# A change to a kernel

A Trainium2 kernel in raw Bass. Each change is traced through the code before it is run; then its result is given, and at the end why.

## The inputs

From the reference program:

~~~python
D_MODEL = 1024
BATCH = 1
SEQ = 256
DEPTH = 1
D_MIX = D_MODEL
D_CONV = D_MIX // 2
CONV_GROUPS = 8
D_GLA = D_MIX - D_CONV
GLA_HEADS = 4
HEAD_V = D_GLA // GLA_HEADS
HEAD_K = HEAD_V // 2
D_GLA_K = GLA_HEADS * HEAD_K
GATE_RANK = 16
GATE_NORMALIZER = 16.0
CHUNK = 64
D_FF = 2816
CONV_WIDTH = 3
EPS = 1e-6
SPLIT_SIZES = (D_CONV, D_CONV, D_CONV,
               D_GLA_K, D_GLA_K, D_GLA, D_GLA,
               GATE_RANK, GATE_RANK)
D_IN = sum(SPLIT_SIZES)
QBLK = 128
P_DIM = 256
MLA_HEADS = 8
Q_LORA = 256
KV_LORA = 128
NOPE_D = 64
ROPE_D = 32
V_D = 64
ROPE_THETA = 10000.0
ML_HEADS = 4
ML_HD = 128
ML_W = ML_HEADS * ML_HD
CONV_K = 4
MIX_W = MLA_HEADS * V_D + ML_W
IN_W = Q_LORA + KV_LORA + ROPE_D + ML_W + ML_W + ML_HEADS + ML_HEADS
N_GROUPS = 4
EXPERTS_PER_GROUP = 8
N_EXPERTS = N_GROUPS * EXPERTS_PER_GROUP
TOP_K = 2
D_EXPERT = 256
MOE_BLK = 128
_drawn_inputs = setup_inputs
def setup_inputs(seed=0):
    out = dict(first_inputs(seed))
    for name, value in second_inputs(seed + 1).items():
        if name != "x":
            out[name + "_2"] = value
    return out
def setup_inputs(seed=0):
    import zlib
    import numpy as np
    out = dict(_drawn_inputs(seed))
    spreads = {}
    factors = {'gate_bias_fwd': 2.871,
     'gate_bias_bwd': 2.804,
     'q_norm_g_2': 8.0,
     'kv_norm_g_2': 7.984,
     'conv_b_2': 3.882,
     'b_igate_2': 64.0,
     'mh_norm_g_2': 13.791,
     'ml_skip_2': 24.863,
     'b_router_group_2': 64.0,
     'b_router_expert_2': 42.057,
     'norm_ple_g_2': 64.0,
     'norm_ffn_g_2': 6.189}
    for name, (base, spread) in spreads.items():
        noise = np.random.default_rng([zlib.crc32(name.encode()), seed]).standard_normal(out[name].shape)
        drawn = base * np.exp(spread * noise) if base else spread * noise
        out[name] = jnp.asarray(drawn.astype(out[name].dtype))
    for name, factor in factors.items():
        out[name] = (out[name] * factor).astype(out[name].dtype)
    return out
~~~

## The kernel

This version passes the check below. Parts that the changes do not touch are left out, as marked.

~~~python
from contextlib import ExitStack
import numpy as np
import concourse.bass as bass
from concourse import mybir
F32 = mybir.dt.float32
F32R = mybir.dt.float32r
BF16 = mybir.dt.bfloat16
I32 = mybir.dt.int32
ALU = mybir.AluOpType
ACT = mybir.ActivationFunctionType
AX = mybir.AxisListType.X
P = 128
SEQ = 256
TB = SEQ // P
D = 1024
KD = D // P
# ... lines 17 to 19 left out
CH = 64
# ... lines 21 to 35 left out
COLS = 4
CAP = P // COLS
# ... lines 38 to 42 left out
UNIT = 4096
SLOTS = 6
# ... lines 45 to 47 left out
ROWS = (("norm_mix_pre", 8), ("norm_ffn_pre", 8), ("conv_a", 12), ("gate_bias_fwd", 2), ("gate_bias_bwd", 2),
        ("gla_head_norm", 1), ("norm_mix_g_2", 8), ("q_norm_g_2", 2), ("kv_norm_g_2", 1), ("conv_w_2", 16),
        ("conv_b_2", 4), ("mh_norm_g_2", 4), ("ml_skip_2", 4), ("norm_ffn_g_2", 8), ("norm_ple_g_2", 8))
def build(nc, a, out):
    with ExitStack() as ctx:
# ... lines 53 to 72 stand in the diff
            "dve_route": (("hmn_ready", 8), ("ym_ready", 2), ("rt_clear", 2), ("pT_ready", 1), ("gsub_ready", 1),
                          ("msub_ready", 1), ("sel_ready", 1)),
        }
        shared = {}
        for group, steps in STEPS.items():
            base = 0
# ... lines 79 to 81 left out
        def at(name, n):
            return n + shared[name][1] if name in shared else n
        def sig(name):
            name = shared[name][0] if name in shared else name
            if name not in sems:
                sems[name] = ctx.enter_context(nc.semaphore(name))
            return sems[name]
        def sb(name, shape, dt=F32):
# ... lines 90 to 100 stand in the diff
        ones = sb("ones", [P, P])
        zb = sb("zb", [P, 512], BF16)
        mask2 = sb("mask2", [P, 2, P])
        epsc = sb("epsc", [P, 1])
        prow = sb("prow", [P, P])
        par = sb("par", [P, P])
        stat = sb("stat", [P, 64])
        small = sb("small", [P, 48])
        cw = sb("cw", [P, 132])[:]
        arena_at = -(-nc.sbuf_base // 32) * 32
        NAR = 19072 - (arena_at // 4 + 19072) % 8
        arena = sb("arena", [P, NAR])
# ... lines 113 to 121 stand in the diff
            col[name] = NROW
            NROW += n
        off = [0]
# ... lines 125 to 129 left out
        def v3(t, a_):
            return t.rearrange("p (a b) -> p a b", a=a_)
        def v4(t, a_, b_):
            return t.rearrange("p (a b c) -> p a b c", a=a_, b=b_)
        yT = hT
        gbT = v3(take(1024), 4)
        mT = v3(take(4 * 258), 4)
        gcT = v3(take(1024), 4)
        cv = gcT
# ... lines 139 to 141 left out
        sgo = v3(take(1024), 4)
        zz = v3(take(1024), 2)
        t1 = v3(take(1024), 2)
        la = v3(take(1024), 2)
# ... lines 146 to 151 stand in the diff
        on = tmp
        tmpP = v4(take(512), 2, 2)
        S_st = v4(take(6 * 256), 6, 2)
        tot = v3(take(16), 2)
        dec = v3(take(16), 2)
        wlr = v3(take(48 * KD), KD)
# ... lines 158 to 165 stand in the diff
        wr = v3(take(288), KD)
        brt = take(36)
# ... lines 168 to 185 left out
        off[0] = FRONT
# ... lines 187 to 197 left out
        off[0] = KEEP
# ... lines 199 to 207 left out
        off[0] = KEEP + UNIT
# ... lines 209 to 213 left out
        off[0] = KEEP + 2 * UNIT
# ... lines 215 to 219 left out
        off[0] = FRONT
# ... lines 221 to 236 left out
        off[0] = ROUTE
# ... lines 238 to 279 left out
        def par_c(name, i, n=1):
            c = col[name] + i
            return par[:, c:c + n]
        w_in = a["w_in"][0].rearrange("(k p) n -> p k n", p=P)
        w_out = a["w_out"][0].rearrange("(k p) n -> p k n", p=P)
        w_up = a["w_up"][0].rearrange("(k p) n -> p k n", p=P)
# ... lines 286 to 292 stand in the diff
        wA = W[:, 5 * UNIT:6 * UNIT][:, 0:KD * 416].rearrange("p (k n) -> p k n", k=KD)
        PAN = [W[:, s * UNIT:(s + 1) * UNIT].rearrange("p (k n) -> p k n", k=KD) for s in range(SLOTS)]
        uq = W[:, 2 * UNIT:2 * UNIT + 1536].rearrange("p (k n) -> p k n", k=2)
        ukv = W[:, 2 * UNIT + 1536:2 * UNIT + 2560]
        wm = W[:, 3 * UNIT:3 * UNIT + 1536].rearrange("p (m h e) -> p m h e", m=3, h=M_HEADS)
# ... lines 298 to 308 stand in the diff
        @block.sync
        def _(sp):
            for b in range(TB):
                sp.dma_start(x_tok[:, b, :], a["x"][0, b * P:(b + 1) * P, :]).then_inc(sig("x_landed"), 16)
            sp.dma_start(wlr, a["w_lr"]).then_inc(sig("wlr_landed"), 16)
# ... lines 314 to 342 stand in the diff
                             (wr[:, :, 0:N_GRP], a["w_router_group_2"][0].rearrange("(k p) n -> p k n", p=P)),
                             (wr[:, :, N_GRP:36], a["w_router_expert_2"][0].rearrange("(k p) n -> p k n", p=P)),
                             (brt[:, 0:N_GRP], a["b_router_group_2"][0:1, :].broadcast_to([P, N_GRP])),
                             (brt[:, N_GRP:36], a["b_router_expert_2"][0:1, :].broadcast_to([P, N_EXP])),
# ... lines 347 to 350 left out
                sp.dma_start(dst, src).then_inc(sig("small_landed"), 16)
# ... lines 352 to 400 left out
        def _(pool):
# ... lines 402 to 418 left out
            pool.affine_select(out=mask2[:, :, 0:CH], in_=mask2[:, :, 0:CH], compare_op=ALU.is_ge, fill=0.0,
                               base=CH - 1, pattern=[[0, 2], [0, CH]], channel_multiplier=-1).then_inc(sig("mask_cut"), 1)
            pool.affine_select(out=mask2[:, :, CH:P], in_=mask2[:, :, CH:P], compare_op=ALU.is_ge, fill=0.0,
                               base=-CH, pattern=[[0, 2], [0, CH]], channel_multiplier=1).then_inc(sig("mask_cut"), 1)
# ... lines 423 to 467 left out
        def _(act):
            def link(ins, count=[0]):
                count[0] += 1
                ins.then_inc(sig("act_chain"), 1)
# ... lines 472 to 478 stand in the diff
                        act.wait_ge(sig("x_landed"), 32)
                    else:
                        act.wait_ge(sig("x_ready"), 2 * (r - 1) + b + 1)
                    link(act.activation(junk[:], x_tok[:, b, :], ACT.Square, scale=D ** -0.5,
# ... lines 483 to 485 left out
                    act.activation(stat[:, 4 * r + 2 + b:4 * r + 3 + b], stat[:, 4 * r + b:4 * r + b + 1], ACT.Sqrt,
                                   bias=epsc[:]).then_inc(sig("std_ready"), 1)
            def post_norm(r):
                for b in range(TB):
                    act.wait_ge(sig("y_done"), 2 * r + b + 1)
                    c = 40 + 4 * r + b
                    link(act.activation(junk[:], ps[:, 4 + 2 * b:6 + 2 * b, :], ACT.Square, scale=D ** -0.5,
                                        accum_out=stat[:, c:c + 1]))
                    act.activation(stat[:, c + 2:c + 3], stat[:, c:c + 1], ACT.Sqrt,
                                   bias=epsc[:]).then_inc(sig("ystd_ready"), 1)
# ... lines 496 to 503 stand in the diff
            link(act.activation(t1, zz, ACT.Abs))
            link(act.activation(t1, t1, ACT.Exp, scale=-1.0))
# ... lines 506 to 511 stand in the diff
            act.wait_ge(sig("cum_ready"), at("cum_ready", 1))
            act.activation(E1, cum, ACT.Exp, scale=1.0 / 16).then_inc(sig("exp_ready"), 1)
            act.activation(E2, cum, ACT.Exp, scale=-1.0 / 16).then_inc(sig("exp_ready"), 1)
# ... lines 515 to 536 stand in the diff
            norm(1)
            for j in range(4):
                b, h = divmod(j, 2)
                act.wait_ge(sig("hT_ready"), 4 + j + 1)
                o = (slice(None), slice(4 * h, 4 * h + 4), slice(b * P, b * P + P))
                act.copy(hT_hl[0][o], hT[o]).then_inc(sig("hT_high"), 1)
            def split_up(p, q, h):
                act.wait_ge(sig(f"up_landed{q}"), h * 32 + 32)
                for c in range(4):
                    if not (isinstance(p, int) and p == 0):
                        act.wait_ge(sig("up_used"), p * 4 + c - 3)
                    act.copy(w_up_hl[0][:, c], U[q][:, :, c // 2, (c % 2) * P:(c % 2 + 1) * P]).then_inc(sig("up_high"), 1)
            def conv_mlp(p, q, h, more=True):
# ... lines 550 to 555 left out
                for g, c in ((0, cgt[q]), (1, cvt[q])):
                    for i in range(2):
                        w = cwp[q][:, 6 * g + 3 * i + 1:6 * g + 3 * i + 2]
                        act.activation(c[:, i, :], ps[:, 2 * q + g, 256 * i:256 * i + 256], ACT.Copy,
                                       scale=w).then_inc(sig("centre_done"), 1)
                act.wait_ge(sig(f"down_landed{q}"), h * 16 + 16)
                for i in range(2):
                    if not (isinstance(p, int) and p == 0):
                        act.wait_ge(sig("down_used"), p * 2 + i)
                    act.copy(w_dn_hl[0][:, i], DN[q][:, i]).then_inc(sig("down_high"), 1)
                act.wait_ge(sig("tap_done"), p * 8 + 9)
                act.activation(gact[q], cgt[q], ACT.Silu).then_inc(sig("gact_ready"), 1)
                act.wait_ge(sig("uact_ready"), p + 2)
                act.copy(uact_hl[0][:, q], uact[q]).then_inc(sig("uact_high"), 1)
# ... lines 570 to 676 left out
            for b in range(TB):
# ... lines 678 to 683 left out
                for half in range(2):
                    act.wait_ge(sig("xo_ready"), 2 * b + half + 1)
                    o = (slice(None), b, slice(512 * half, 512 * half + 512))
                    act.activation(junk[:, 512 * half:512 * half + 512], x_tok[o], ACT.Square, scale=D ** -0.5,
                                   accum_out=small[:, 34 + 2 * b + half:35 + 2 * b + half]).then_inc(sig("xsq_ready"), 1)
                act.wait_ge(sig("ms_ready"), b + 1)
                act.activation(stat[:, 22 + b:23 + b], small[:, 38 + b:39 + b], ACT.Sqrt,
                               bias=epsc[:]).then_inc(sig("fstd_ready"), 1)
        @block.vector
        def _(dve):
            def link(ins, count=[0]):
                count[0] += 1
                ins.then_inc(sig("dve_chain"), 1)
                dve.wait_ge(sig("dve_chain"), count[0])
# ... lines 698 to 703 left out
            def norm(r, gain):
# ... lines 705 to 710 left out
                for j in range(4):
                    b, h = divmod(j, 2)
                    dve.wait_ge(sig("hT_done"), 4 * r + j + 1)
                    dve.tensor_tensor(hT[:, 4 * h:4 * h + 4, b * P:(b + 1) * P],
                                      ps[:, h, :].rearrange("p (k t) -> p k t", k=4),
                                      par_c(gain, 4 * h, 4).unsqueeze(2).broadcast_to([P, 4, P]),
                                      ALU.mult).then_inc(sig("hT_ready"), 1)
            def post_norm(r):
                dve.wait_ge(sig("gbc_landed"), 16 * (r + 1))
                for b in range(TB):
                    c = 42 + 4 * r + b
                    dve.wait_ge(sig("ystd_ready"), 2 * r + b + 1)
                    link(dve.reciprocal(stat[:, c:c + 1], stat[:, c:c + 1]))
                    link(dve.scalar_tensor_tensor(hn[:, b, :], ps[:, 4 + 2 * b:6 + 2 * b, :].rearrange("p a b -> p (a b)"),
# ... lines 725 to 730 stand in the diff
                                  par_c(name, 0, 2).unsqueeze(2).broadcast_to([P, 2, SEQ]), ALU.add).then_inc(sig("z_ready"), 1)
            dve.wait_ge(sig("z_ready"), at("z_ready", 2))
            dve.wait_ge(sig("ln_ready"), at("ln_ready", 1))
            link(dve.scalar_tensor_tensor(la, zz, 0.0, t1, ALU.min, ALU.subtract))
# ... lines 735 to 740 left out
            dve.tensor_tensor(v3(tmp[:, 0, :], 8), totf[:, 0:8].unsqueeze(2).broadcast_to([P, 8, CH]),
                              v3(cum[:, 0, :], 8), ALU.subtract).then_inc(sig("rest_half"), 1)
            link(dve.tensor_tensor(tmp[:, 1, :], cum[:, 1, :], la[:, 1, :], ALU.subtract))
            dve.tensor_tensor(v3(cum[:, 1, :], 8), totf[:, 8:16].unsqueeze(2).broadcast_to([P, 8, CH]),
# ... lines 745 to 787 stand in the diff
                for d in range(2):
                    bank, o = KV_AT[d][k]
                    kv = v3(ps[:, bank, o:o + 256], 2)
                    if k == 0:
                        ins = dve.tensor_copy(S_st[:, 3 * d], kv)
                        link(ins)
                        continue
                    c = (k, 3 - k)[d]
                    for j in range(2):
# ... lines 797 to 815 stand in the diff
                b, h = divmod(j, 2)
                o = (slice(None), slice(4 * h, 4 * h + 4), slice(b * P, b * P + P))
                dve.wait_ge(sig("hT_high"), j + 1)
                dve.tensor_tensor(hT_hl[1][o], hT[o], hT_hl[0][o].bitcast(F32), ALU.subtract).then_inc(sig("hT_low"), 1)
            def split_up(p, q):
                for c in range(4):
                    dve.wait_ge(sig("up_high"), p * 4 + c + 1)
                    dve.tensor_tensor(w_up_hl[1][:, c], U[q][:, :, c // 2, (c % 2) * P:(c % 2 + 1) * P],
                                      w_up_hl[0][:, c].bitcast(F32), ALU.subtract).then_inc(sig("up_low"), 1)
            def conv_mlp(p, q, h, more=True):
# ... lines 826 to 843 left out
                for i in range(2):
                    dve.wait_ge(sig("down_high"), p * 2 + i + 1)
                    dve.tensor_tensor(w_dn_hl[1][:, i], DN[q][:, i], w_dn_hl[0][:, i].bitcast(F32),
                                      ALU.subtract).then_inc(sig("down_low"), 1)
# ... lines 848 to 854 left out
            dve.sem_inc(sig("tap_done"), 1)
            dve.sem_inc(sig("uact_ready"), 1)
# ... lines 857 to 1085 left out
            def dve_step(n, g, r):
# ... lines 1087 to 1091 left out
                scale = stat[:, 14:16].unsqueeze(2).broadcast_to([P, 2, COLS * CAP])
# ... lines 1093 to 1108 left out
            for g in range(NGRP8):
                if g == NGRP8 - 1:
                    for q in range(4):
                        b, half = divmod(q, 2)
# ... lines 1113 to 1124 left out
            for b in range(TB):
                dve.wait_ge(sig("std_ready"), 2 * 4 + b + 1)
                dve.reciprocal(stat[:, 18 + b:19 + b], stat[:, 18 + b:19 + b]).then_inc(sig("rple_ready"), 1)
            dve.wait_ge(sig("pw_ready"), 4)
            for b in range(TB):
                for half in range(2):
                    dve.wait_ge(sig("sgate_ready"), 2 * b + half + 1)
# ... lines 1132 to 1137 left out
                dve.wait_ge(sig("gbc_landed"), 48)
# ... lines 1139 to 1144 left out
        def _(pe):
# ... lines 1146 to 1152 left out
            def norm(r):
                for j in range(4):
                    b, h = divmod(j, 2)
                    pe.wait_ge(sig("hn_ready"), 2 * r + b + 1)
                    if j >= 2:
                        pe.wait_ge(sig("hT_ready"), 4 * r + j - 1)
                    for k in range(4):
# ... lines 1160 to 1172 stand in the diff
            pe.wait_ge(sig("wlr_landed"), 16)
# ... lines 1174 to 1180 stand in the diff
            for d in range(2):
                for j in range(2):
                    last = pe.matmul(ps[:, 4 + d, 256 * j:256 * j + 256], gup[32 * d:32 * d + RANK, j * P:(j + 1) * P], lr[32 * d:32 * d + RANK, :],
# ... lines 1184 to 1214 stand in the diff
                        c = 256 * j + b * P
                        last = pe.matmul(ps[:, (5, 6, 7, 2)[g], 256 * j + P * d:256 * j + P * d + P],
                                         k_in[r:r + 64, d, c:c + P], q_in[r:r + 64, d, c:c + P], start=True, stop=True)
                last.then_inc(sig("scores_done"), 1)
            pe.wait_ge(sig("qk_ready"), at("qk_ready", 6))
            for b in range(TB):
                for d in range(2):
                    for j in range(2):
# ... lines 1223 to 1230 stand in the diff
                    b, r = c // 2, 64 * (c % 2)
                    bank, o = KV_AT[d][k]
                    for j in range(2):
                        for hh in range(2):
                            last = pe.matmul(ps[64 * hh:64 * hh + 64, bank, o + P * j:o + P * j + P],
                                             kot[r:r + 64, b, d, j, 64 * hh:64 * hh + 64],
# ... lines 1237 to 1250 stand in the diff
                        k = (c - 1, 2 - c)[d]
                        if k < 0:
                            continue
                        for h in range(HEADS):
                            j, hh = divmod(h, 2)
                            o = 256 * b + P * j
                            last = pe.matmul(ps[r:r + 64, 6 + hh, o:o + P],
                                             q_in[64 * hh:64 * hh + 64, d, 256 * j + c * CH:256 * j + (c + 1) * CH],
# ... lines 1259 to 1291 stand in the diff
                for c in range(4):
                    pe.wait_ge(sig("up_low"), p * 4 + c + 1)
                    o = ps[:, 2 * q + c // 2, 256 * (c % 2):256 * (c % 2) + 256]
                    for k in range(KD):
# ... lines 1296 to 1306 left out
            pe.sem_inc(sig("down_used"), 1)
# ... lines 1308 to 1316 left out
            for b in range(TB):
# ... lines 1318 to 1321 left out
                last.then_inc(sig("y_done"), 1)
            pe.wait_ge(sig("y_done"), 4)
            pe.sem_inc(sig("mlp_done"), 2)
# ... lines 1325 to 1660 left out
~~~

## The check

Each version is built for the chip and then run in the instruction-level simulator with its race detector on. The run must end, and the outputs must be finite and agree with the reference within bounds. A version can fail by a data race, a semaphore race, a deadlock, NaN or inf, wrong values, a read of memory that it has not written, or a refusal by the build. The simulator fills memory that was never written with NaN and refuses most reads of bytes that still belong to an earlier tile.

## Change 1, to the kernel above

~~~diff
--- before.py
+++ after.py
@@ -53,20 +53,20 @@
         sems = {}
         STEPS = {
             "pe_mix1": (("lr_done", 1), ("q_done", 1), ("pre_done", 2), ("k_done", 1), ("v_done", 2), ("gc_done", 2),
-                        ("gv_done", 2), ("gb_done", 2), ("go_done", 2), ("scores_done", 4), ("kot_done", 2),
-                        ("kv_done", 3), ("o_done", 2), ("onT_done", 2)),
+                        ("scores_done", 4), ("kot_done", 2), ("gv_done", 2), ("kv_done", 3), ("gb_done", 2),
+                        ("o_done", 2), ("go_done", 2), ("onT_done", 2)),
             "pe_mix2": (("icol_done", 1), ("c_done", 2), ("if_done", 1), ("kr_done", 1), ("xm_done", 2), ("cT_done", 2),
                         ("z2_done", 2), ("qa_done", 4), ("ka_done", 4), ("v2_done", 2), ("gT_done", 1), ("negM_done", 2),
                         ("mq_done", 2), ("mk_done", 2), ("mv_done", 2)),
             "pe_route": (("hmT_done", 2), ("y2_done", 2), ("logits_done", 1), ("pT_done", 1), ("rank_done", 1)),
             "act_mix1": (("lr_ready", 1), ("q_ready", 1), ("ln_ready", 1), ("k_ready", 1), ("v_ready", 2),
-                         ("exp_ready", 4), ("gc_ready", 2), ("gb_ready", 2), ("sgo_ready", 2), ("kot_ready", 2),
-                         ("osq_ready", 1), ("ostd_ready", 1)),
+                         ("exp_ready", 4), ("gc_ready", 2), ("kot_ready", 2), ("gb_ready", 2),
+                         ("osq_ready", 1), ("ostd_ready", 1), ("sgo_ready", 2)),
             "act_mix2": (("cstd_ready", 1), ("gln_ready", 1), ("cs_ready", 2), ("xm_ready", 2), ("sz_ready", 2),
                          ("xc_ready", 4), ("qn_ready", 4), ("kn_ready", 4), ("v2_ready", 2), ("floor_ready", 1),
                          ("mq_ready", 2), ("mk_ready", 2), ("mv_ready", 2), ("wexp_ready", 4)),
-            "dve_mix1": (("z_ready", 2), ("rest_half", 1), ("cum_ready", 1), ("qk_ready", 6), ("m_ready", 2),
-                         ("conv_a", 9), ("ya_ready", 1), ("PT_ready", 4), ("oms_ready", 1), ("on_ready", 2),
+            "dve_mix1": (("z_ready", 2), ("rest_half", 1), ("cum_ready", 1), ("qk_ready", 6), ("PT_ready", 4),
+                         ("m_ready", 2), ("conv_a", 9), ("ya_ready", 1), ("oms_ready", 1), ("on_ready", 2),
                          ("yb_ready", 2)),
             "dve_mix2": (("icol_ready", 1), ("cn_ready", 4), ("gz_ready", 2), ("cT_ready", 2), ("gates_ready", 1),
                          ("conv2_done", 4), ("kr_ready", 1), ("qr_ready", 4), ("ucol_ready", 1)),
@@ -90,11 +90,13 @@
             return ctx.enter_context(nc.sbuf_tensor(name, shape, dt))
         ps = ctx.enter_context(nc.psum_tensor("ps", [P, 8, 512], F32))
         x_tok = sb("x_tok", [P, TB, D])
+        hh_at = -(-nc.sbuf_base // 32) * 32
         hh = sb("hh", [P, 2 * TB * D])
         hn = hh[:, 0:TB * D].rearrange("p (b d) -> p b d", b=TB)
         hT = hh[:, TB * D:2 * TB * D].rearrange("p (k t) -> p k t", k=KD)
-        W_at = nc.sbuf_base
+        W_at = -(-nc.sbuf_base // 32) * 32
         W = sb("W", [P, SLOTS * UNIT])
+        junk_at = -(-nc.sbuf_base // 32) * 32
         junk = sb("junk", [P, D])
         gbc = sb("gbc", [P, D])
         ident = sb("ident", [P, P])
@@ -113,9 +115,8 @@
         def split_pair(name, base, word, n):
             return [nc.alloc_sbuf_tensor_at(f"{name}_{part}", [P, n], F32R, offset=base + 4 * (word + k * n)).ap()
                     for k, part in enumerate(("high", "low"))]
-        def slot(n):
-            s = (n % SLOTS) * UNIT
-            return W[:, s:s + UNIT]
+        def rounded(name, base, word, n):
+            return nc.alloc_sbuf_tensor_at(name, [P, n], F32R, offset=base + 4 * word).ap()
         col = {}
         NROW = 0
         for name, n in ROWS:
@@ -146,6 +147,8 @@
         cum = v3(take(1024), 2)
         E1, E2 = t1, zz
         tmp = v3(take(1024), 2)
+        off[0] += -off[0] % 8
+        Q_IN = off[0]
         q_in = v3(take(1024), 2)
         k_in = v3(take(1024), 2)
         k_out = v3(take(1024), 2)
@@ -158,8 +161,11 @@
         lr = take(256)
         gup = take(256)
         rmask = take(512)
-        kot = hn[:, 0, :].rearrange("p (b d j c) -> p b d j c", b=2, d=2, j=2)
-        PT = hn[:, 1, :].rearrange("p (b h i) -> p b h i", b=2, h=4)
+        kot = cum.rearrange("p d t -> p (d t)").rearrange("p (b d j c) -> p b d j c", b=2, d=2, j=2)
+        PT = la.rearrange("p d t -> p (d t)").rearrange("p (b h i) -> p b h i", b=2, h=4)
+        osq = E2
+        h1 = [v3(rounded("h1_high", junk_at, 0, 2 * D), KD), v3(rounded("h1_low", hh_at, 0, 2 * D), KD)]
+        y1 = [v3(rounded("y1_high", arena_at, Q_IN, 2 * D), KD), v3(rounded("y1_low", hh_at, 2 * D, 2 * D), KD)]
         off[0] = 0
         iot = take(SEQ)
         ustrict = take(P)
@@ -286,7 +292,11 @@
         w_down = a["w_down"][0].rearrange("(k p) n -> p k n", p=P)
         dense = [(w_in[:, :, c:c + 512], 512) for c in (C_Q, C_V, C_GC, C_GV, C_GB, C_GO)]
         dense += [(w_out[:, :, c:c + 512], 512) for c in (0, 512)]
-        N_D1 = len(dense)
+        RAW = (2, 3, 0, 5)
+        HIGH = (1, 4)
+        PANEL_DONE = (("k_done", 1), ("v_done", 2), ("gc_done", 2), ("gv_done", 2), ("gb_done", 2), ("go_done", 2), ("y_done", 2))
+        dense_low = [rounded(f"dense_low{s}", W_at, s * UNIT, UNIT) for s in RAW]
+        dense_high = [rounded(f"dense_high{s}", W_at, s * UNIT, UNIT) for s in HIGH]
         w_in2 = a["w_in_2"][0].rearrange("(k p) n -> p k n", p=P)
         w_o = a["w_o_2"][0].rearrange("(k p) n -> p k n", p=P)
         w_pg = a["w_ple_gate_2"][0].rearrange("(k p) n -> p k n", p=P)
@@ -298,11 +308,16 @@
         w_moe = a["w_moe"]
         wple = ring(PLE_AT)[:, 0:2048].rearrange("p (k n) -> p k n", k=2)
         wpg = [ring(NCHUNK + 1 + h).rearrange("p (k n) -> p k n", k=KD) for h in range(2)]
-        def panel(n, width=512):
-            return slot(n)[:, 0:KD * width].rearrange("p (k n) -> p k n", k=KD)
+        def panel(n):
+            s = RAW[n % 4] * UNIT
+            return W[:, s:s + UNIT].rearrange("p (k n) -> p k n", k=KD)
+        def panel_hl(n):
+            return [t.rearrange("p (k n) -> p k n", k=KD) for t in (dense_high[n % 2], dense_low[n % 4])]
+        def piece(t, n, c):
+            return t[:, 2 * c:2 * c + 2, :] if n in (1, 6, 7) else t[:, :, c * P:(c + 1) * P]
         U = [W[:, s * UNIT:(s + 1) * UNIT].rearrange("p (k g n) -> p k g n", k=KD, g=2) for s in (2, 3)]
         DN = [W[:, 4 * UNIT + s * 2048:4 * UNIT + (s + 1) * 2048].rearrange("p (i n) -> p i n", i=2) for s in (0, 1)]
-        KV_AT = (((3, 0), (1, 0), (3, 256)), ((0, 0), (4, 0), (0, 256)))
+        KV_AT = (((0, 0), (0, 256), (1, 0)), ((1, 256), (5, 0), (5, 256)))
         def o_ps(b):
             return ps[:, 6:8, 256 * b:256 * b + 256].rearrange("p h (j c) -> p h j c", j=2)
         block = ctx.enter_context(nc.Block())
@@ -314,29 +329,30 @@
             for n, (src, width) in enumerate(dense):
                 if n == 1:
                     sp.wait_ge(sig("frow_landed"), 16)
-                if n >= SLOTS:
-                    sp.wait_ge(sig("panel_used"), n - SLOTS + 1)
-                sp.dma_start(panel(n, width), src).then_inc(sig(f"landed{n % SLOTS}"), 16)
+                if n >= 4:
+                    sp.wait_ge(sig(PANEL_DONE[n - 4][0]), at(*PANEL_DONE[n - 4]))
+                sp.dma_start(panel(n), src).then_inc(sig(f"landed{n % 4}"), 16)
                 if n == 0:
                     for i, name in enumerate(("gate_up_fwd", "gate_up_bwd")):
                         sp.dma_start(gup[32 * i:32 * i + RANK, :], a[name][0]).then_inc(sig("gup_landed"), 16)
-            sp.wait_ge(sig("panel_used"), 5)
             def load_up(i, s):
                 for g in range(2):
                     sp.dma_start(U[s][:, :, g, :],
                                  w_up[:, :, bass.ds(i * 256 + g * D_FF, 256)]).then_inc(sig(f"up_landed{s}"), 16)
             def load_down(i, s):
                 sp.dma_start(DN[s], w_down[:, bass.ds(i * 2, 2), :]).then_inc(sig(f"down_landed{s}"), 16)
+            sp.wait_ge(sig("gb_done"), at("gb_done", 2))
             load_up(0, 0)
+            sp.wait_ge(sig("go_done"), at("go_done", 2))
+            load_up(1, 1)
+            sp.wait_ge(sig("y_done"), 2)
             load_down(0, 0)
-            load_up(1, 1)
             load_down(1, 1)
             def reload(i, q):
                 sp.wait_ge(sig("up_low"), i * 8 + 4 * q + 4)
                 load_up(i * 2 + q + 2, q)
                 sp.wait_ge(sig("down_low"), i * 4 + 2 * q + 2)
                 load_down(i * 2 + q + 2, q)
-            sp.wait_ge(sig("panel_used"), N_D1)
             sp.dma_start(wA, w_in2[:, :, 0:416]).then_inc(sig("a2_landed"), 16)
             sp.wait_ge(sig("x_ready"), 2)
             for dst, src in ((wif, w_in2[:, :, C2_I:C2_I + 8]),
@@ -472,7 +488,6 @@
                 act.wait_ge(sig("act_chain"), count[0])
             act.dma_start(prow[0:NROW, :], a["rows"]).then_inc(sig("rows_landed"), 16)
             act.dma_start(frow3, a["conv_ffn"][0].rearrange("t (r c) -> r t c", c=P)).then_inc(sig("frow_landed"), 16)
-            act.dma_start(gbc[:], a["norm_mix_post"][0:1, :].broadcast_to([P, D])).then_inc(sig("gbc_landed"), 16)
             def norm(r, halves=range(TB)):
                 for b in halves:
                     if r == 0:
@@ -496,8 +511,21 @@
             act.wait_ge(sig("cleared"), 8)
             act.activation(small[:, 47:48], epsc[:], ACT.Sqrt).then_inc(sig("table_ready"), 1)
             norm(0)
+            for j in range(4):
+                b, h = divmod(j, 2)
+                act.wait_ge(sig("hT_ready"), j + 1)
+                o = (slice(None), slice(4 * h, 4 * h + 4), slice(b * P, b * P + P))
+                act.copy(h1[0][o], hT[o]).then_inc(sig("h1_high"), 1)
+            def round_panel(n, chunks=range(4)):
+                act.wait_ge(sig(f"landed{n % 4}"), 16 * (n // 4 + 1))
+                if n >= 2:
+                    act.wait_ge(sig(PANEL_DONE[n - 2][0]), at(*PANEL_DONE[n - 2]))
+                for c in chunks:
+                    act.copy(piece(panel_hl(n)[0], n, c), piece(panel(n), n, c)).then_inc(sig("dense_high"), 1)
+            round_panel(0)
             act.wait_ge(sig("lr_done"), at("lr_done", 1))
             act.copy(lr[0:48], ps[0:48, 2, 0:SEQ]).then_inc(sig("lr_ready"), 1)
+            round_panel(1)
             act.wait_ge(sig("q_done"), at("q_done", 1))
             act.mul(qT, ps[:, 3, :], 0.125).then_inc(sig("q_ready"), 1)
             act.wait_ge(sig("z_ready"), at("z_ready", 2))
@@ -506,6 +534,7 @@
             act.activation(t1, t1, ACT.Ln, bias=1.0).then_inc(sig("ln_ready"), 1)
             act.wait_ge(sig("k_done"), at("k_done", 1))
             act.copy(kT, ps[:, 6, :]).then_inc(sig("k_ready"), 1)
+            round_panel(2)
             for b in range(TB):
                 act.wait_ge(sig("v_done"), at("v_done", b + 1))
                 act.copy(v_tok[:, b, :], ps[:, (7, 2)[b], :]).then_inc(sig("v_ready"), 1)
@@ -515,22 +544,36 @@
             act.activation(dec, tot, ACT.Exp, scale=1.0 / 16).then_inc(sig("exp_ready"), 1)
             act.wait_ge(sig("rest_ready"), 1)
             act.activation(tmp, tmp, ACT.Exp, scale=1.0 / 16).then_inc(sig("exp_ready"), 1)
+            round_panel(3)
             for h in range(2):
                 act.wait_ge(sig("gc_done"), at("gc_done", h + 1))
                 act.copy(gcT[:, 2 * h:2 * h + 2, :], ps[:, 3 + h, :]).then_inc(sig("gc_ready"), 1)
+            round_panel(4)
+            for b in range(TB):
+                act.wait_ge(sig("kot_done"), at("kot_done", b + 1))
+                act.copy(kot[:, b], ps[:, b, :]).then_inc(sig("kot_ready"), 1)
+            round_panel(5)
             for h in range(2):
                 act.wait_ge(sig("gb_done"), at("gb_done", h + 1))
-                act.copy(gbT[:, 2 * h:2 * h + 2, :], ps[:, (7, 2)[h], :]).then_inc(sig("gb_ready"), 1)
+                act.copy(gbT[:, 2 * h:2 * h + 2, :], ps[:, 2 + h, :]).then_inc(sig("gb_ready"), 1)
+            round_panel(6, (0, 1))
+            act.wait_ge(sig("o_done"), at("o_done", 2))
+            act.activation(osq, ps[:, 6:8, :], ACT.Square).then_inc(sig("osq_ready"), 1)
+            act.wait_ge(sig("ya_ready"), at("ya_ready", 1))
+            act.copy(y1[0][:, 0:4, :], yT[:, 0:4, :]).then_inc(sig("y1_high"), 1)
+            act.wait_ge(sig("oms_ready"), at("oms_ready", 1))
+            act.activation(stat[:, 28:36], stat[:, 20:28], ACT.Sqrt, scale=1.0 / P, bias=epsc[:]).then_inc(sig("ostd_ready"), 1)
+            round_panel(6, (2, 3))
             for h in range(2):
                 act.wait_ge(sig("go_done"), at("go_done", h + 1))
-                act.activation(sgo[:, 2 * h:2 * h + 2, :], ps[:, 3 + h, :], ACT.Silu).then_inc(sig("sgo_ready"), 1)
-            for b in range(TB):
-                act.wait_ge(sig("kot_done"), at("kot_done", b + 1))
-                act.copy(kot[:, b], ps[:, b, :]).then_inc(sig("kot_ready"), 1)
-            act.wait_ge(sig("o_done"), at("o_done", 2))
-            act.activation(v3(junk[:], 2), ps[:, 6:8, :], ACT.Square).then_inc(sig("osq_ready"), 1)
-            act.wait_ge(sig("oms_ready"), at("oms_ready", 1))
-            act.activation(stat[:, 28:36], stat[:, 20:28], ACT.Sqrt, scale=1.0 / P, bias=epsc[:]).then_inc(sig("ostd_ready"), 1)
+                act.activation(sgo[:, 2 * h:2 * h + 2, :], ps[:, 4 + h, :], ACT.Silu).then_inc(sig("sgo_ready"), 1)
+            act.dma_start(gbc[:], a["norm_mix_post"][0:1, :].broadcast_to([P, D])).then_inc(sig("gbc_landed"), 16)
+            round_panel(7, (0, 1))
+            for b in range(TB):
+                act.wait_ge(sig("yb_ready"), at("yb_ready", b + 1))
+                o = (slice(None), slice(4, 8), slice(b * P, b * P + P))
+                act.copy(y1[0][o], yT[o]).then_inc(sig("y1_high"), 1)
+            round_panel(7, (2, 3))
             post_norm(0)
             act.wait_ge(sig("x_ready"), 2)
             act.dma_start(gbc[:], a["norm_ffn_post"][0:1, :].broadcast_to([P, D])).then_inc(sig("gbc_landed"), 16)
@@ -725,6 +768,18 @@
                                                   stat[:, c:c + 1], gbc[:], ALU.mult, ALU.mult))
                     dve.tensor_tensor(x_tok[:, b, :], x_tok[:, b, :], hn[:, b, :], ALU.add).then_inc(sig("x_ready"), 1)
             norm(0, "norm_mix_pre")
+            for j in range(4):
+                b, h = divmod(j, 2)
+                o = (slice(None), slice(4 * h, 4 * h + 4), slice(b * P, b * P + P))
+                dve.wait_ge(sig("h1_high"), j + 1)
+                dve.tensor_tensor(h1[1][o], hT[o], h1[0][o].bitcast(F32), ALU.subtract).then_inc(sig("h1_low"), 1)
+            def remainder(n, chunks=range(4)):
+                for c in chunks:
+                    dve.wait_ge(sig("dense_high"), 4 * n + c + 1)
+                    dve.tensor_tensor(piece(panel_hl(n)[1], n, c), piece(panel(n), n, c),
+                                      piece(panel_hl(n)[0], n, c).bitcast(F32), ALU.subtract).then_inc(sig("dense_low"), 1)
+            remainder(0)
+            remainder(1)
             for d, name in enumerate(("gate_bias_fwd", "gate_bias_bwd")):
                 dve.wait_ge(sig("pre_done"), at("pre_done", d + 1))
                 dve.tensor_tensor(v3(zz[:, d, :], 2), v3(ps[:, 4 + d, :], 2),
@@ -745,43 +800,30 @@
                               v3(tmp[:, 1, :], 8), ALU.subtract).then_inc(sig("cum_ready"), 1)
             dve.wait_ge(sig("rest_half"), at("rest_half", 1))
             dve.sem_inc(sig("rest_ready"), 1)
+            remainder(2)
             dve.wait_ge(sig("q_ready"), at("q_ready", 1))
             dve.wait_ge(sig("k_ready"), at("k_ready", 1))
             for s, (dst, src, e) in enumerate(((q_in, qT, E1), (k_in, kT, E2), (k_out, kT, tmp))):
                 dve.wait_ge(sig("exp_ready"), at("exp_ready", (1, 2, 4)[s]))
                 for d in range(2):
                     dve.tensor_tensor(dst[:, d, :], src, e[:, d, :], ALU.mult).then_inc(sig("qk_ready"), 1)
+            remainder(3)
+            dve.wait_ge(sig("mask_cut"), 4)
+            for g in range(4):
+                b, hh_ = divmod(g, 2)
+                dve.wait_ge(sig("scores_done"), at("scores_done", g + 1))
+                link(dve.tensor_tensor(tmpP, v4(ps[:, (5, 6, 7, 2)[g], :], 2, 2),
+                                       mask2[:].unsqueeze(1).broadcast_to([P, 2, 2, P]), ALU.mult))
+                dve.tensor_tensor(PT[:, b, hh_:4:2, :], tmpP[:, :, 0, :], tmpP[:, :, 1, :],
+                                  ALU.add).then_inc(sig("PT_ready"), 1)
+                dve.wait_ge(sig("PT_ready"), at("PT_ready", g + 1))
+            remainder(4)
             for h in range(2):
                 dve.wait_ge(sig("gc_ready"), at("gc_ready", h + 1))
                 dve.wait_ge(sig("gv_done"), at("gv_done", h + 1))
-                dve.tensor_tensor(mT[:, 2 * h:2 * h + 2, 1:257], v3(ps[:, 5 + h, :], 2), gcT[:, 2 * h:2 * h + 2, :],
+                dve.tensor_tensor(mT[:, 2 * h:2 * h + 2, 1:257], v3(ps[:, 3 + h, :], 2), gcT[:, 2 * h:2 * h + 2, :],
                                   ALU.mult).then_inc(sig("m_ready"), 1)
             dve.wait_ge(sig("m_ready"), at("m_ready", 2))
-            for tap in range(3):
-                for t in range(4):
-                    w = par_c("conv_a", 4 * tap + t)
-                    src = mT[:, t, tap:tap + 256]
-                    if tap == 0:
-                        ins = dve.tensor_scalar(cv[:, t, :], src, w, None, ALU.mult)
-                    else:
-                        ins = dve.scalar_tensor_tensor(cv[:, t, :], src, w, cv[:, t, :], ALU.mult, ALU.add)
-                    if t == 3:
-                        link(ins)
-                    else:
-                        ins.then_inc(sig("conv_a"), 1)
-                dve.wait_ge(sig("conv_a"), at("conv_a", 3 * (tap + 1)))
-            dve.wait_ge(sig("gb_ready"), at("gb_ready", 2))
-            dve.wait_ge(sig("go_done"), at("go_done", 2))
-            dve.tensor_tensor(yT[:, 0:4, :], cv, gbT, ALU.mult).then_inc(sig("ya_ready"), 1)
-            dve.wait_ge(sig("mask_cut"), 4)
-            for g in range(4):
-                b, hh = divmod(g, 2)
-                dve.wait_ge(sig("scores_done"), at("scores_done", g + 1))
-                link(dve.tensor_tensor(tmpP, v4(ps[:, (5, 6, 7, 2)[g], :], 2, 2),
-                                       mask2[:].unsqueeze(1).broadcast_to([P, 2, 2, P]), ALU.mult))
-                dve.tensor_tensor(PT[:, b, hh:4:2, :], tmpP[:, :, 0, :], tmpP[:, :, 1, :],
-                                  ALU.add).then_inc(sig("PT_ready"), 1)
-                dve.wait_ge(sig("PT_ready"), at("PT_ready", g + 1))
             dec4 = dec.rearrange("p d (j c) -> p d j c", j=2)
             for k in range(3):
                 dve.wait_ge(sig("kv_done"), at("kv_done", 3))
@@ -797,19 +839,45 @@
                         link(dve.scalar_tensor_tensor(S_st[:, 3 * d + k, j, :], S_st[:, 3 * d + k - 1, j, :],
                                                       dec4[:, d, j, c:c + 1], kv[:, j, :], ALU.mult, ALU.add))
                 dve.sem_inc(sig("S_ready"), 1)
+            for tap in range(3):
+                for t in range(4):
+                    w = par_c("conv_a", 4 * tap + t)
+                    src = mT[:, t, tap:tap + 256]
+                    if tap == 0:
+                        ins = dve.tensor_scalar(cv[:, t, :], src, w, None, ALU.mult)
+                    else:
+                        ins = dve.scalar_tensor_tensor(cv[:, t, :], src, w, cv[:, t, :], ALU.mult, ALU.add)
+                    if t == 3:
+                        link(ins)
+                    else:
+                        ins.then_inc(sig("conv_a"), 1)
+                dve.wait_ge(sig("conv_a"), at("conv_a", 3 * (tap + 1)))
+            remainder(5)
+            dve.wait_ge(sig("gb_ready"), at("gb_ready", 2))
+            dve.tensor_tensor(yT[:, 0:4, :], cv, gbT, ALU.mult).then_inc(sig("ya_ready"), 1)
+            remainder(6, (0, 1))
             dve.wait_ge(sig("osq_ready"), at("osq_ready", 1))
-            dve.tensor_reduce(stat[:, 20:28], v3(junk[:], 8), AX, ALU.add).then_inc(sig("oms_ready"), 1)
+            dve.tensor_reduce(stat[:, 20:28], v3(osq.rearrange("p a t -> p (a t)"), 8), AX, ALU.add).then_inc(sig("oms_ready"), 1)
+            dve.wait_ge(sig("y1_high"), 1)
+            dve.tensor_tensor(y1[1][:, 0:4, :], yT[:, 0:4, :], y1[0][:, 0:4, :].bitcast(F32), ALU.subtract).then_inc(sig("y1_low"), 1)
             dve.wait_ge(sig("ostd_ready"), at("ostd_ready", 1))
             link(dve.reciprocal(stat[:, 28:36], stat[:, 28:36]))
             for b in range(TB):
                 dve.tensor_tensor(on[:, b, :].rearrange("p (j h c) -> p h j c", j=2, h=2), o_ps(b),
                                   v4(stat[:, 28:36], 2, 2)[:, :, b, :].unsqueeze(3).broadcast_to([P, 2, 2, P]),
                                   ALU.mult).then_inc(sig("on_ready"), 1)
+            remainder(6, (2, 3))
             dve.wait_ge(sig("sgo_ready"), at("sgo_ready", 2))
             for b in range(TB):
                 dve.wait_ge(sig("onT_done"), at("onT_done", b + 1))
                 dve.scalar_tensor_tensor(yT[:, 4:8, b * P:(b + 1) * P], v3(ps[:, b, :], 4), par_c("gla_head_norm", 0),
                                          sgo[:, :, b * P:(b + 1) * P], ALU.mult, ALU.mult).then_inc(sig("yb_ready"), 1)
+            remainder(7, (0, 1))
+            for b in range(TB):
+                o = (slice(None), slice(4, 8), slice(b * P, b * P + P))
+                dve.wait_ge(sig("y1_high"), b + 2)
+                dve.tensor_tensor(y1[1][o], yT[o], y1[0][o].bitcast(F32), ALU.subtract).then_inc(sig("y1_low"), 1)
+            remainder(7, (2, 3))
             post_norm(0)
             norm(1, "norm_ffn_pre")
             for j in range(4):
@@ -1160,13 +1228,17 @@
                         last = pe.transpose(ps[:, h, k * P:(k + 1) * P], hn[:, b, (4 * h + k) * P:(4 * h + k + 1) * P], ident[:])
                     last.then_inc(sig("hT_done"), 1)
                 pe.wait_ge(sig("hT_ready"), 4 * r + 4)
-            def landed(n):
-                pe.wait_ge(sig(f"landed{n % SLOTS}"), 16 * (n // SLOTS + 1))
-            def project_T(n, tile, bank, signal, used=False):
+            def product(o, lhs, rhs, first, last_k):
+                pe.matmul(o, lhs[0], rhs[0], start=first, stop=False, skip_group_check=True)
+                pe.matmul(o, lhs[0], rhs[1], start=False, stop=False, skip_group_check=True)
+                return pe.matmul(o, lhs[1], rhs[0], start=False, stop=last_k, skip_group_check=True)
+            def project_T(n, tile, bank, signal):
                 for i in range(2):
+                    pe.wait_ge(sig("dense_low"), 4 * n + tile + i + 1)
+                    o = slice((tile + i) * P, (tile + i + 1) * P)
                     for k in range(KD):
-                        last = pe.matmul(ps[:, bank, 256 * i:256 * i + 256], panel(n)[:, k, (tile + i) * P:(tile + i + 1) * P],
-                                         hT[:, k, :], start=(k == 0), stop=(k == KD - 1))
+                        last = product(ps[:, bank, 256 * i:256 * i + 256], [t[:, k, o] for t in panel_hl(n)],
+                                       [t[:, k, :] for t in h1], k == 0, k == KD - 1)
                 last.then_inc(sig(signal), 1)
             norm(0)
             pe.wait_ge(sig("params_out"), 3)
@@ -1174,7 +1246,7 @@
             for k in range(KD):
                 last = pe.matmul(ps[0:48, 2, 0:SEQ], wlr[:, k, :], hT[:, k, :], start=(k == 0), stop=(k == KD - 1))
             last.then_inc(sig("lr_done"), 1)
-            landed(0)
+            pe.wait_ge(sig("h1_low"), 4)
             project_T(0, 0, 3, "q_done")
             pe.wait_ge(sig("gup_landed"), 32)
             pe.wait_ge(sig("lr_ready"), at("lr_ready", 1))
@@ -1184,31 +1256,23 @@
                                      start=True, stop=True)
                 last.then_inc(sig("pre_done"), 1)
             project_T(0, 2, 6, "k_done")
-            pe.wait_ge(sig("k_done"), at("k_done", 1))
-            pe.sem_inc(sig("panel_used"), 1)
-            landed(1)
             for b in range(TB):
                 for k in range(KD):
-                    last = pe.matmul(ps[:, (7, 2)[b], :], hT[:, k, b * P:(b + 1) * P], panel(1)[:, k, :],
-                                     start=(k == 0), stop=(k == KD - 1))
+                    pe.wait_ge(sig("dense_low"), 4 + k // 2 + 1)
+                    last = product(ps[:, (7, 2)[b], :], [t[:, k, b * P:(b + 1) * P] for t in h1],
+                                   [t[:, k, :] for t in panel_hl(1)], k == 0, k == KD - 1)
                 last.then_inc(sig("v_done"), 1)
-            pe.wait_ge(sig("v_done"), at("v_done", 2))
-            pe.sem_inc(sig("panel_used"), 1)
-            for n, banks, name, free in ((2, (3, 4), "gc", (("q_ready", 1), ("z_ready", 1))),
-                                         (3, (5, 6), "gv", (("z_ready", 2), ("k_ready", 1))),
-                                         (4, (7, 2), "gb", (("v_ready", 1), ("v_ready", 2))),
-                                         (5, (3, 4), "go", (("gc_ready", 1), ("gc_ready", 2)))):
-                landed(n)
+            def project(n, name, banks, free):
                 for h in range(2):
                     pe.wait_ge(sig(free[h][0]), at(*free[h]))
                     project_T(n, 2 * h, banks[h], name + "_done")
-                pe.wait_ge(sig(name + "_done"), at(name + "_done", 2))
-                pe.sem_inc(sig("panel_used"), 1)
+            project(2, "gc", (3, 4), (("q_ready", 1), ("z_ready", 1)))
+            pe.wait_ge(sig("z_ready"), at("z_ready", 2))
             for g in range(4):
                 b, hh = divmod(g, 2)
                 r = 64 * hh
                 pe.wait_ge(sig("qk_ready"), at("qk_ready", 4))
-                free = (("m_ready", 1), ("m_ready", 2), ("gb_ready", 1), ("gb_ready", 2))[g]
+                free = (("k_ready", 1), ("k_ready", 1), ("v_ready", 1), ("v_ready", 2))[g]
                 pe.wait_ge(sig(free[0]), at(*free))
                 for j in range(2):
                     for d in range(2):
@@ -1223,8 +1287,9 @@
                         o = (2 * d + j) * P
                         last = pe.transpose(ps[:, b, o:o + P], k_out[:, d, 256 * j + b * P:256 * j + b * P + P], ident[:])
                 last.then_inc(sig("kot_done"), 1)
-            pe.wait_ge(sig("sgo_ready"), at("sgo_ready", 2))
+            project(3, "gv", (3, 4), (("gc_ready", 1), ("gc_ready", 2)))
             pe.wait_ge(sig("kot_ready"), at("kot_ready", 2))
+            pe.wait_ge(sig("PT_ready"), at("PT_ready", 1))
             for k in range(3):
                 for d in range(2):
                     c = (k, 3 - k)[d]
@@ -1237,14 +1302,14 @@
                                              v_tok[r:r + 64, b, (2 * j + hh) * P:(2 * j + hh + 1) * P], start=True, stop=True)
                 last.then_inc(sig("kv_done"), 1)
             pe.wait_ge(sig("PT_ready"), at("PT_ready", 4))
+            project(4, "gb", (2, 3), (("PT_ready", 4), ("m_ready", 1)))
+            pe.wait_ge(sig("S_ready"), 3)
             for b in range(TB):
                 for h in range(HEADS):
                     j, hh = divmod(h, 2)
                     o = 256 * b + P * j
                     pe.matmul(ps[:, 6 + hh, o:o + P], PT[:, b, h, :], v_tok[:, b, h * P:(h + 1) * P],
                               start=(j == 0), stop=False, skip_group_check=True)
-                if b == 0:
-                    pe.wait_ge(sig("S_ready"), 3)
                 for c in (2 * b, 2 * b + 1):
                     r = 64 * (c % 2)
                     for d in range(2):
@@ -1259,33 +1324,32 @@
                                              S_st[64 * hh:64 * hh + 64, 3 * d + k, j, :],
                                              start=False, stop=True, skip_group_check=True)
                 last.then_inc(sig("o_done"), 1)
-            for b in range(TB):
-                pe.wait_ge(sig("kot_ready"), at("kot_ready", b + 1))
+            project(5, "go", (4, 5), (("m_ready", 2), ("m_ready", 2)))
+            for b in range(TB):
                 pe.wait_ge(sig("on_ready"), at("on_ready", b + 1))
                 for h in range(HEADS):
                     last = pe.transpose(ps[:, b, h * P:(h + 1) * P], on[:, b, h * P:(h + 1) * P], ident[:])
                 last.then_inc(sig("onT_done"), 1)
-            def project_tok(n0, signal):
+            pe.wait_ge(sig("y1_low"), 1)
+            pe.wait_ge(sig("sgo_ready"), at("sgo_ready", 2))
+            for half in range(2):
                 for b in range(TB):
-                    for h in range(2):
-                        landed(n0 + h)
-                        for k in range(KD):
-                            last = pe.matmul(ps[:, 4 + 2 * b + h, :], yT[:, k, b * P:(b + 1) * P], panel(n0 + h)[:, k, :],
-                                             start=(k == 0), stop=(k == KD - 1))
-                    last.then_inc(sig(signal), 1)
-            pe.wait_ge(sig("ya_ready"), at("ya_ready", 1))
-            pe.wait_ge(sig("yb_ready"), at("yb_ready", 2))
-            project_tok(6, "y_done")
-            pe.wait_ge(sig("y_done"), 2)
-            pe.sem_inc(sig("panel_used"), 2)
+                    for k in range(4):
+                        pe.wait_ge(sig("dense_low"), 4 * (6 + half) + k // 2 + 1)
+                        product(ps[:, 4 + 2 * b + half, :], [t[:, k, b * P:(b + 1) * P] for t in y1],
+                                [t[:, k, :] for t in panel_hl(6 + half)], k == 0, False)
+            for b in range(TB):
+                pe.wait_ge(sig("y1_low"), b + 2)
+                for half in range(2):
+                    for k in range(4, KD):
+                        pe.wait_ge(sig("dense_low"), 4 * (6 + half) + k // 2 + 1)
+                        last = product(ps[:, 4 + 2 * b + half, :], [t[:, k, b * P:(b + 1) * P] for t in y1],
+                                       [t[:, k, :] for t in panel_hl(6 + half)], False, k == KD - 1)
+                last.then_inc(sig("y_done"), 1)
             norm(1)
             pe.wait_ge(sig("x_ready"), 2)
             for n in range(4):
                 pe.matmul(ps[:, 4 + n, :], zb[:, 0:P], zb[:], start=True, stop=False, skip_group_check=True)
-            def product(o, lhs, rhs, first, last_k):
-                pe.matmul(o, lhs[0], rhs[0], start=first, stop=False, skip_group_check=True)
-                pe.matmul(o, lhs[0], rhs[1], start=False, stop=False, skip_group_check=True)
-                return pe.matmul(o, lhs[1], rhs[0], start=False, stop=last_k, skip_group_check=True)
             def up(p, q):
                 if not (isinstance(p, int) and p == 0):
                     pe.wait_ge(sig("tap_done"), p * 8 - 7)
~~~

### Trace

1. Hunks in order.
 - STEPS: re-orders pe_mix1, act_mix1, dve_mix1.
 - `hh_at`, `W_at`, `junk_at`: aligned bases. `slot` goes, `rounded` comes.
 - Arena: `Q_IN` padded to 8 words. kot moves to cum, PT to la, osq to E2. h1 lies over junk+gbc and hn; y1 over q_in+k_in and hT.
 - Panels: RAW slots 2,3,0,5; HIGH slots 1,4; `KV_AT` in banks 0,1,5.
 - sync: DMA waits become PANEL_DONE waits.
 - ACT: h1 rounding, `round_panel`, later gbc load, y1 high.
 - DVE: remainders, reordered blocks.
 - PE: three-pass `product`, new project order, split y loop.

2. Do shared counts match issue order? PE issues lr, q, pre×2, k, v×2, gc×2, scores×4, kot×2, gv×2, kv×3, gb×2, o×2, go×2, onT×2, exactly the new tuple. ACT issues lr, q, ln, k, v×2, exp×4, gc×2, kot×2, gb×2, osq, ostd, sgo×2: the same. DVE issues z, rest_half, cum, qk×6, PT×4, m×2, conv_a×9, ya, oms, on×2, yb×2: the same. y1_high, dense_low and S_ready are separate semaphores.

3. h1 over live bytes? h1 high is 2048 words from `junk_at`: junk, then gbc. ACT's Square writes of junk in `norm(0)` precede hT_ready, on which h1 waits. The early gbc load is gone; the new one follows `go_done` 2, h1's last PE read. h1 low covers hn. DVE's `norm` loop waits for hT_done 4, so every transpose of hn has ended before the first h1 low write. For j=0 it writes k 0..3, t 0..127, the bytes of hn block 0, which are free.

4. y1 over live bytes? y1 high replaces q_in and k_in; ACT waits for `o_done` 2 before osq, and the y1 copy follows. PE read k_in in scores, earlier still. y1 low is hT, hence yT itself: the subtract is elementwise in place, after `y1_high` 1 (then 2, 3), which ACT posts after reading yT. The b=0 and b=1 pieces are disjoint, and k 0..3 is untouched by yb. hT as norm output is last read by lr and by the h1 split, both before ya. Sound.

5. Panel slots. Panel 0 is slot 2, 1 is 3, 2 is 0, 3 is 5, 4 is 2 again. The load of n=4 waits for `k_done` 1, and q and k are all that panel 0 feeds; n=5 for v_done 2, n=6 for gc_done 2, n=7 for gv_done 2. High of n=2 reuses slot 1 after `PANEL_DONE[0]`; n=7 reuses slot 4 after go_done 2. Low replaces raw in place, with DVE waiting for dense_high 4n+c+1. `landed0` reaches 32 for n=4, matching 16·(n//4+1).

6. The split chunks. dense_high runs 24 after panel 5, then 26, 28, 30, 32 through 6(0,1), 6(2,3), 7(0,1), 7(2,3); the DVE order is the same. `piece` cuts k pairs for n in 1,6,7, and PE waits for 4n+k//2+1: k=0 at n=7 gives 29, k=7 gives 32. Panel 0's column chunks match `tile + i`: q needs 1,2 and k needs 3,4.

7. Deadlock, first part? DVE does remainder(0) and (1) before z. remainder(1) needs ACT's round_panel(1), behind lr_ready, and PE's lr precedes any dense wait. pre needs lr_ready; z follows; ACT then passes z_ready, ln, k_done, round_panel(2), v. DVE's remainder(2) follows cum_ready, and ACT reaches round_panel(2) without cum. PE gc needs dense_low 12. round_panel(3) follows exp_ready 4, while remainder(3) comes after qk. No cycle.

8. Deadlock, second part. round_panel(4) needs gc_done 2. PE's scores and kot need only qk and copies. gv needs dense_low 16, before PT in DVE. remainder(4) comes before m; gb needs 20 and m_ready 1. round_panel(5) needs gv_done. DVE's S follows m and kv_done 3, then conv, remainder(5), gb_ready, ya. o needs S_ready 3, already posted. ACT 6(0,1) needs gb_done; osq needs o_done; y1 high needs ya. DVE posts oms before its y1_high 1 wait, and ACT's y1 high does not need oms. go needs dense_low 24. sgo and on lead to onT, yb, and 7(0,1) needs go_done. Every chain ends.

9. PSUM hand-overs. gc in 3,4 after q_ready and z_ready 1. Scores bank 5 after z_ready 2, bank 6 after k_ready, 7 and 2 after v_ready 1, 2. gv in 3,4 after gc_ready. kv in 0,1,5 after kot_ready 2 and PT_ready 1. gb in 2,3 after PT_ready 4 and m_ready 1. o in 6,7 after PT_ready 4. go in 4,5: bank 4 by m_ready 2, bank 5 by the earlier S_ready 3. y in 4..7: sgo_ready 2 frees 4,5, on_ready 2 frees 6,7. onT in 0,1 after S_ready 3.

10. Do row tiles now share a bank in kv? Order: bank 0 r=0, bank 1 r=64, bank 0 r=64, bank 5 r=0, bank 1 r=0, bank 5 r=64. The old table kept one r per bank; the new one does not. The Trainium skill's PSUM page says different row tiles may not access one bank at the same time. Between the two users of each bank stand at least four matmuls. Its TensorE page has matmuls start and end in program order; bank 0 at r=64 queues behind four matmuls on the same rows, which themselves start after the r=0 group. Overlap looks excluded by that spacing, though no semaphore enforces it. It remains the weakest place.

11. Accumulation. `start=(k == 0)` in project_T for i=1 clears bits of a bank whose i=0 half is complete, so data stay. In y, each of four banks starts once at k=0 and continues with first=False at k=4; nothing else writes those banks between. The kv products do not accumulate. The product sums high·high, high·low, low·high: a small error.

12. Other aliases. kot over cum: ACT writes after kot_done, which follows qk, hence all exps of cum. PT over la: la's readers on DVE precede cum_ready. osq over zz: [P,2,512] both sides, with E2's DVE readers finished before scores. Growth is at most seven arena words.

13. Later loads: U slot 2 after gb_done, U slot 3 after go_done, DN slot 4 and wA slot 5 after y_done 2. Any use of `slot`, `N_D1`, `project_tok` or `panel_used` in omitted lines, and where frow3 lies, cannot be seen.

14. Weighing: counts, slots, aliases and waits all close. The riskiest new access is the kv writes of two row tiles to one bank, closed by four intervening in-order matmuls; among buffers, y1 low over yT, closed by `dve.wait_ge(sig("y1_high"), b + 2)`. The forecast is a pass.

Verdict before the run: it passes the check (chance of passing: 77 in 100).

### Result

The version failed with a data race.

~~~text
PsumBankConflict: PSUM bank conflict (core 0): PE WRITE(ps) and the earlier PE WRITE(ps) both use PSUM bank 0, partitions 0-31, and nothing orders them: the earlier instruction is PE instruction #395 and engine PE is only synchronized with PE instructions through #296. PSUM collision: two Tensor Engine matmuls from different row tiles (stationary operands at SBUF partitions 0 and 64, tiling mode 64x64) write the same PSUM bank quadrant (partitions 0-63 and 0-63) without ordering. The PE array runs different row tiles of one tiling mode concurrently; on trn2 this is NRT error 1004 (PSUM_COLLISION) at 4 or more fp32 columns per matmul and silently wrong sums at 1-2 columns.
Prior Instruction I-3329 :  PE Matmult out=[dt.float32@ps_set+128:[[4096, 64], [1, 128]]] in=[dt.float32@arena_set+4360:[[19072, 64], [1, 128]], dt.float32@arena_set+9352:[[19072, 64], [1, 64]]] start_tensor_calc=True stop_tensor_calc=True tile_size=(64, 64) tile_position=(0, 0) 
Current Instruction I-3335 :  PE Matmult out=[dt.float32@ps_set+256:[[4096, 64], [1, 128]]] in=[dt.float32@arena_set+1224712:[[19072, 64], [1, 128]], dt.float32@arena_set+1229832:[[19072, 64], [1, 64]]] start_tensor_calc=True stop_tensor_calc=True tile_size=(64, 64) tile_position=(64, 0) 
~~~

## Trying a fix

Step 10 found it: bank 0 takes kv at stationary partition 0 (ps+128, k=0) and then at partition 64 (ps+256, k=1) from the new `KV_AT`. Banks 1 and 5 mix likewise. Three products per row tile need four banks; bank 6 is free after `PT_ready` 2.

~~~diff
--- before.py
+++ after.py
@@ -318,5 +318,5 @@
         U = [W[:, s * UNIT:(s + 1) * UNIT].rearrange("p (k g n) -> p k g n", k=KD, g=2) for s in (2, 3)]
         DN = [W[:, 4 * UNIT + s * 2048:4 * UNIT + (s + 1) * 2048].rearrange("p (i n) -> p i n", i=2) for s in (0, 1)]
-        KV_AT = (((0, 0), (0, 256), (1, 0)), ((1, 256), (5, 0), (5, 256)))
+        KV_AT = (((0, 0), (1, 0), (0, 256)), ((5, 0), (6, 0), (5, 256)))
         def o_ps(b):
             return ps[:, 6:8, 256 * b:256 * b + 256].rearrange("p h (j c) -> p h j c", j=2)
@@ -1290,5 +1290,5 @@
             project(3, "gv", (3, 4), (("gc_ready", 1), ("gc_ready", 2)))
             pe.wait_ge(sig("kot_ready"), at("kot_ready", 2))
-            pe.wait_ge(sig("PT_ready"), at("PT_ready", 1))
+            pe.wait_ge(sig("PT_ready"), at("PT_ready", 2))
             for k in range(3):
                 for d in range(2):
~~~

Banks 0 and 6 now take only row tile 0, banks 1 and 5 only row tile 64. `PT_ready` 2 frees scores banks 5 and 6 and depends on no later PE work, so no cycle arises. The o products reuse bank 6 only after `S_ready` 3, when DVE has read every kv product. Signal counts and SBUF space stay unchanged. The main risk is a later fault in the rounded y or feed-forward section that this conflict hid. Chance of passing: 85 in 100.

The patched version passed the check.

The patched version passed, so within the check the new bank table and its wait hold and no second fault appeared; it was not run on a chip. It cures the fault and keeps all of the change but the kv bank table and the start of kv, which now waits for the second score group instead of the first. "Banks 0 and 6 now take only row tile 0, banks 1 and 5 only row tile 64" holds for kv alone: scores write bank 5 from row 0 and bank 6 from row 64. Those are ordered by `PT_ready` 2. The table and the wait were not tested apart.

## Why change 1 failed

The deciding rule stands in the message and on the PSUM page of the Trainium skill: different row tiles of one tiling mode may not write one bank quadrant at once, and software must order them. Before the change each bank took kv from one row tile, banks 3 and 4 at r=0, banks 0 and 1 at r=64.

A real overlap collides on the chip. Whether these matmuls, with five others between them, overlap there was not run.

The trace in hindsight. Step 10 went wrong. It found the mixed banks and cited the rule, then closed it: "Overlap looks excluded by that spacing, though no semaphore enforces it." Step 14 repeated that as "closed by four intervening in-order matmuls". Spacing was taken for ordering. Program order of starts and ends still lets different row tiles run concurrently, so it gives no completion of the first write before the second begins. In the printed kv loop no wait separates the six groups.

Step 10 also noted that the old table kept one r per bank. That property was the protection, and the patched version restores it with a fourth bank. The step's count of at least four matmuls between users is right; five lie between the named pair.

To carry over. When a bank table for matmuls whose operands cover only part of the 128 partitions is rewritten, list bank, quadrant, tiling mode and operand start partition per issue; two row tiles of one tiling mode in one bank and quadrant need a completion wait or an explicit drain between them, since in-order issue with other matmuls between is neither.
